# A change to a kernel

A Trainium2 kernel in raw Bass for eight cores. Each change is traced through the code before it is run; then its result is given, and at the end why.

## The inputs

From the reference program:

~~~python
D_MODEL = 2048
BATCH = 4
SEQ = 2048
DEPTH = 2
DEC_BATCH = 128
DEC_SEQ = 1
D_MIX_A = D_MODEL // 2
A_HEADS = 8
A_HEAD_DIM = D_MIX_A // A_HEADS
CHUNK = 128
D_MIX_B = D_MODEL // 2
POOL_WINDOWS = (2, 4, 8, 16)
POOL_GROUPS = 4
POOL_GROUP_DIM = D_MIX_B // POOL_GROUPS
POOL_BUF = 15
D_MIX_C = D_MODEL // 2
CONV_WIDTH = 31
CONV_BUF = CONV_WIDTH - 1
N_BRANCH = 3
N_IN = 2 * D_MIX_A + D_MIX_B + 2 * D_MIX_C + N_BRANCH * D_MODEL
D_FF = ((8 * D_MODEL // 3 + 255) // 256) * 256
LN_EPS = 1e-5
def setup_inputs(seed: int = 0) -> dict:
    key = jax.random.key(seed)
    ks = jax.random.split(key, 26)
    beta = (8.0 * DEPTH) ** -0.25
    def nrm(k, shape, scale):
        return jax.random.normal(k, shape, jnp.float32) * scale
    def gain(k, shape):
        return 1.0 + nrm(k, shape, 0.02)
    L = DEPTH
    return {
        "x_prompt": nrm(ks[0], (BATCH, SEQ, D_MODEL), 1.0),
        "x_sample": nrm(ks[1], (DEC_BATCH, DEC_SEQ, D_MODEL), 1.0),
        "state_pool": nrm(ks[2], (L, DEC_BATCH, POOL_BUF, D_MIX_B), 1.0),
        "state_conv": nrm(ks[3], (L, DEC_BATCH, CONV_BUF, D_MIX_C), 1.0),
        "w_in": nrm(ks[4], (L, D_MODEL, N_IN), D_MODEL ** -0.5),
        "b_in": nrm(ks[5], (L, N_IN), 0.02),
        "a_ln_g": gain(ks[6], (L, D_MIX_A)),
        "a_ln_b": nrm(ks[7], (L, D_MIX_A), 0.02),
        "a_ws": nrm(ks[8], (L, A_HEADS, CHUNK, CHUNK), 0.5 * CHUNK ** -0.5),
        "a_bs": 1.0 + nrm(ks[9], (L, A_HEADS, CHUNK), 0.1),
        "w_a_out": nrm(ks[10], (L, D_MIX_A, D_MODEL), beta * D_MIX_A ** -0.5),
        "b_w_group": nrm(ks[11], (L, POOL_GROUPS, POOL_GROUP_DIM, POOL_GROUP_DIM), POOL_GROUP_DIM ** -0.5),
        "b_scale": 1.0 + nrm(ks[12], (L, D_MIX_B), 0.1),
        "w_b_out": nrm(ks[13], (L, D_MIX_B, D_MODEL), beta * D_MIX_B ** -0.5),
        "c_w_dw": nrm(ks[14], (L, CONV_WIDTH, D_MIX_C), CONV_WIDTH ** -0.5),
        "c_b_dw": nrm(ks[15], (L, D_MIX_C), 0.02),
        "c_ln_g": gain(ks[16], (L, D_MIX_C)),
        "c_ln_b": nrm(ks[17], (L, D_MIX_C), 0.02),
        "w_c_out": nrm(ks[18], (L, D_MIX_C, D_MODEL), beta * D_MIX_C ** -0.5),
        "w_out": nrm(ks[19], (L, D_MODEL, D_MODEL), beta * D_MODEL ** -0.5),
        "ln1_g": gain(ks[20], (L, D_MODEL)),
        "ln1_b": nrm(ks[21], (L, D_MODEL), 0.02),
        "w_ffn_up": nrm(ks[22], (L, D_MODEL, 2 * D_FF), D_MODEL ** -0.5),
        "w_ffn_down": nrm(ks[23], (L, D_FF, D_MODEL), beta * D_FF ** -0.5),
        "ln2_g": gain(ks[24], (L, D_MODEL)),
        "ln2_b": nrm(ks[25], (L, D_MODEL), 0.02),
    }
~~~

## The kernel

This version passes the check below. Parts that the changes do not touch are left out, as marked.

~~~python
import numpy as np
from contextlib import ExitStack
import concourse.bass as bass
import concourse.mybir as mybir
from concourse.bass_utils import run_bass_kernel_spmd
F32 = mybir.dt.float32
BF16 = mybir.dt.bfloat16
AF = mybir.ActivationFunctionType
ALU = mybir.AluOpType
AX = mybir.AxisListType
D = 2048
NIN = 11264
# ... lines 13 to 28 left out
class Signal:
    def __init__(self, nc, stack, name, known):
        self.sem = stack.enter_context(nc.semaphore(name))
        self.name = name
        self.n = 0
        self.after = {}
        self.known = known
    def up(self, *key, by=1):
        self.n += by
        assert key not in self.after, (self.name, key)
        self.after[key] = self.n
        return by
    def at(self, *key):
        if self.known is None:
            return 1
        return self.known["sig", self.name][key]
# ... lines 45 to 48 left out
    def wait_ge(self, sig, value):
        if self.seen.get(sig.name, 0) < value:
            self.seen[sig.name] = value
            self.engine.wait_ge(sig.sem, value)
# ... lines 53 to 65 left out
        before = self.order[i - self.size] if i >= self.size else None
# ... lines 67 to 80 left out
        self.before = {}
# ... lines 82 to 86 left out
    def of(self, *key):
        return self.place[key]
    def give(self, sig, *key):
        assert key in self.place and key not in self.back, key
        self.back[key] = (sig, sig.n)
BB = (((0, 367), (367, 367), (734, 366)), ((0, 357), (357, 357), (714, 356)))
FB = (((0, 357), (357, 357), (714, 356)), ((0, 347), (347, 347), (694, 346)))
QB = (((0, 352), (352, 351), (703, 351)), ((30, 342), (372, 341), (713, 341)))
WIDTH = (1070, 1040)
X_PIECES = BB[0] + ((COL_F, 68),)
THIRDS = ((0, 16), (16, 16), (32, 12))
START_F = ((0, 0), (1, 0), (0, 1), (1, 1), (2, 0), (2, 1), (0, 2), (1, 2), (2, 2))
START_C = (("c", 0, 0), ("c", 1, 0), ("c", 0, 1), ("c", 1, 1), ("b", 0, 0), ("b", 0, 1), ("c", 0, 2), ("c", 1, 2), ("b", 0, 2))
BRANCHES = (1, 2, 0)
HALO_V = 9
def rows_of(l, t):
    return 128 if t < 8 else WIDTH[l] - NP
def v_tiles(l):
    return [(8, COL_S, 16)] + ([(HALO_V, COL_H, 128)] if l == 0 else []) + [(t, t * 128, 128) for t in range(8)]
def panel_loads():
    for l in range(DEPTH):
        for key in (("c", 0), ("c", 1), ("b", 0), ("c", 2), ("c", 3), ("c", 4), ("b", 1), ("c", 5), ("b", 2), ("c", 6),
                    ("c", 7), ("b", 3)):
            yield (l,) + key
        yield from rest_of_layer(l)
def panel_releases():
    for l in range(DEPTH):
        for key in (("c", 0), ("c", 1), ("c", 2), ("b", 0), ("c", 3), ("b", 1), ("c", 4), ("c", 5), ("b", 2), ("c", 6),
                    ("c", 7), ("b", 3)):
            yield (l,) + key
# ... lines 117 to 147 left out
PACKED = packed_panels()
def emit(nc, known):
    def din(name, shape):
        return nc.dram_tensor(name, list(shape), F32, kind="ExternalInput").ap()
    def dout(name, shape):
        return nc.dram_tensor(name, list(shape), F32, kind="ExternalOutput").ap()
# ... lines 154 to 183 left out
    gkeep = [nc.dram_tensor(f"gkeep{i}", [128, 1088], BF16, kind="Internal").ap() for i in range(2)]
    xkeep = nc.dram_tensor("xkeep", [WIDTH[0], D], F32, kind="Internal").ap()
    with ExitStack() as st:
        def sb(name, shape, dt=F32):
            return st.enter_context(nc.sbuf_tensor(name, list(shape), dt))
# ... lines 189 to 205 left out
        stats = [sb(f"stats{i}", [128, 32]) for i in range(10)]
# ... lines 207 to 213 left out
        ps = [st.enter_context(nc.psum_tensor(f"ps{i}", [128, 512], F32)) for i in range(8)]
        psb = [p.bitcast(BF16) for p in ps]
# ... lines 216 to 228 left out
        glu = [part(xf_, i * 2176, [128, 1088], BF16) for i in range(2)]
# ... lines 230 to 232 left out
        shifted = part(xf_, A3, [128, 4, 1082], BF16)
# ... lines 234 to 249 left out
        vbf = part(xf_, A3, [128, 10, 1024], BF16)
# ... lines 251 to 268 left out
        def spread(ap, *dims):
            return bass.AP(ap.tensor, ap.offset, [list(ap.ap[0])] + [list(d) for d in dims])
# ... lines 271 to 282 left out
        xst = [signal(f"x{t}_stored") for t in range(9)]
# ... lines 284 to 288 left out
        full = signal("psum_full")
# ... lines 290 to 298 left out
        vb = signal("vbf_made")
# ... lines 300 to 306 left out
        glx = signal("glu_made")
        dg = signal("taps_made")
        wdl = signal("taps_loaded")
        gst = [signal(f"glu{i}_stored") for i in range(2)]
        shl = [signal(f"glu{i}_shifted") for i in range(2)]
        cv = signal("conv_made")
# ... lines 313 to 344 left out
        def _(pe):
# ... lines 346 to 365 left out
            def matmuls(Wv, K, o0, src, c0, n, *key):
                b = open_bank(*key)
                for k in range(K):
                    ins = pe.matmul(ps[b][:, 0:n], lhsT=Wv[:, k, o0:o0 + 128], rhs=src[:, k, c0:c0 + n],
                                    start=k == 0, stop=k == K - 1)
                ins.then_inc(full.sem, full.up(*key))
            def transposes(l, at, t):
                R = rows_of(0 if at == "in" else l, t)
# ... lines 374 to 397 left out
            def conv_pe(l, ch):
                W.wait_ge(dg, dg.at(l, ch))
                W.wait_ge(shl[ch % 2], shl[ch % 2].at(l, ch, 3))
                for i, (q0, n) in enumerate(QB[l]):
                    b = open_bank("cv", l, ch, i)
                    for m in range(8):
                        for g in range(4):
                            ins = pe.matmul(ps[b][32 * g:32 * g + 32, 0:n], lhsT=tapw[ch % 2][:, g * 8 + m, :],
                                            rhs=shifted[:, g, q0 + 4 * m:q0 + 4 * m + n],
                                            start=m == 0, stop=m == 7, tile_position=(0, 32 * g))
                    ins.then_inc(full.sem, full.up("cv", l, ch, i))
            def pool_mix(l, g):
                W.wait_ge(wgl, wgl.at(l, 3))
                W.wait_ge(pl, pl.at(l, 2 * g + 1))
                for dd in range(2):
                    for i, (c0, n) in enumerate(FB[l]):
                        matmuls(WG[:, 2 * g:2 * g + 2, :], 2, dd * 128, pooled, c0, n, "bm", l, 2 * g + dd, i)
            def branches_cb(l):
# ... lines 416 to 434 left out
                for ch in range(2, 8):
                    for i in range(3):
                        c_block(l, ch, i)
                    if ch % 2:
                        pool_mix(l, ch // 2 - 1)
                    if ch == 7:
                        conv_pe(l, 5)
                    for i in range(3):
                        b_block(l, ch - 1, i)
                    if ch < 7:
                        conv_pe(l, ch - 2)
                conv_pe(l, 6)
# ... lines 447 to 453 stand in the diff
                W.wait_ge(cas, cas.at(l, 7))
                for kind, src in (("sum", csum), ("sumsq", csq)):
                    b = open_bank(kind, l, j)
                    pe.matmul(ps[b][:, 0:n], lhsT=ones32[:, :], rhs=src[:, c0:c0 + n], start=True,
                              stop=True).then_inc(full.sem, full.up(kind, l, j))
            def v_tile(l, at, c0, R):
                for hh in range(2):
                    b = open_bank("v", l, at, hh)
                    pe.matmul(ps[b][0:R, 0:512], lhsT=sel[:, hh, 0:R], rhs=row[:, 0:512], start=True, stop=False)
                    for k in range(16):
                        need_panel(l, "v", hh, k // 8)
                        ins = pe.matmul(ps[b][0:R, 0:512], lhsT=xT[:, k, c0:c0 + R],
                                        rhs=panel(8, 512, l, "v", hh, k // 8)[:, k % 8, :], start=False, stop=k == 15)
                    ins.then_inc(full.sem, full.up("v", l, at, hh))
            def u_panel(l, p):
                need_panel(l, "u", p)
                for cc in range(2):
                    for i, (c0, n) in enumerate(FB[l]):
                        matmuls(panel(16, 256, l, "u", p), 16, cc * 128, xT, c0, n, "u", l, p * 2 + cc, i)
                slots.give(full, l, "u", p)
            def mix(l, h):
                for a in range(2):
                    b = open_bank("mix", l, h, a)
                    bias = spread(row[:, h % 4 * 128:h % 4 * 128 + 128], [0, 4], [1, 128])
                    pe.matmul(ps[b][:, 0:512].rearrange("p (a b) -> p a b", b=128), lhsT=sel[:, 2 + h // 4, :], rhs=bias,
                              start=True, stop=False)
                    for tt in range(4):
                        W.wait_ge(lnd, lnd.at(l, "v", a * 4 + tt))
                        ins = pe.matmul(ps[b][:, tt * 128:tt * 128 + 128], lhsT=vbf[:, a * 4 + tt, h * 128:(h + 1) * 128],
                                        rhs=wmT[:, h, :], start=False, stop=tt == 3)
                    ins.then_inc(full.sem, full.up("mix", l, h, a))
            def mix_tail(l):
                W.wait_ge(vb, vb.at(l, 8))
                W.wait_ge(lnd, lnd.at(l, "v", 7))
                for hh in range(2):
                    b = open_bank("mix_s", l, hh)
                    pe.matmul(ps[b][:, 0:64].rearrange("p (a b) -> p a b", b=16), lhsT=sel[:, 2 + hh, :],
                              rhs=spread(row[:, 0:512], [128, 4], [0, 16]), start=True, stop=False)
                    for h4 in range(4):
                        h = hh * 4 + h4
                        ins = pe.matmul(ps[b][:, h4 * 16:h4 * 16 + 16], lhsT=vbf[0:16, 8, h * 128:(h + 1) * 128],
                                        rhs=wdg[:, h, :], start=False, stop=h4 == 3)
                    ins.then_inc(full.sem, full.up("mix_s", l, hh))
                for hh in range(2 if l == 0 else 0):
                    b = open_bank("mix_h", l, hh)
                    pe.matmul(ps[b][:, 0:120].rearrange("p (a b) -> p a b", b=30), lhsT=sel[:, 2 + hh, :],
                              rhs=spread(row[:, 98:512], [128, 4], [1, 30]), start=True, stop=False)
                    for h4 in range(4):
                        h = hh * 4 + h4
                        ins = pe.matmul(ps[b][:, h4 * 30:h4 * 30 + 30], lhsT=vbf[:, HALO_V, h * 128:(h + 1) * 128],
                                        rhs=wmH[:, h, :], start=False, stop=h4 == 3)
                    ins.then_inc(full.sem, full.up("mix_h", l, hh))
            def rows_out(l, src, n, kind):
                for half in range(2):
                    b = open_bank("rows", l, kind, half)
                    for c4 in range(4):
                        ins = pe.transpose(ps[b][0:n, c4 * 128:(c4 + 1) * 128], src[:, half * 4 + c4, :], ident[:, :])
                    ins.then_inc(full.sem, full.up("rows", l, kind, half))
            def branch_a(l):
                W.wait_ge(sell, sell.at("all"))
                W.wait_ge(mixw, mixw.at(l))
                need_xT(l, "in", 0, NTOK if l == 0 else WIDTH[0])
# ... lines 516 to 521 stand in the diff
                    for kh in range(2):
                        slots.give(full, l, "v", hh, kh)
                u_panel(l, 0)
                u_panel(l, 1)
                mix(l, 0)
                mix(l, 1)
                u_panel(l, 2)
                mix(l, 2)
                mix(l, 3)
                u_panel(l, 3)
                mix(l, 4)
                mix(l, 5)
                W.wait_ge(glx, glx.at(l, 7))
# ... lines 535 to 540 left out
            def merge(l):
                for dp in range(8):
                    for bi in BRANCHES:
                        src = (uT, bmix, cact)[bi]
                        for cc in range(2):
                            for i, (c0, n) in enumerate(FB[l]):
# ... lines 547 to 551 left out
                                elif bi == 1:
# ... lines 553 to 555 left out
                                matmuls(panel(8, 256, l, "br", dp, bi), 8, cc * 128, src, c0, n, "br", l, dp, bi, cc, i)
                        slots.give(full, l, "gate", dp, bi)
                        slots.give(full, l, "br", dp, bi)
            def out_tile(l, db, t):
                R = rows_of(l, t)
                b = open_bank("out", l, db, t)
                for k in range(16):
                    need_panel(l, "out", db, k // 8)
                    ins = pe.matmul(ps[b][0:R, 0:512], lhsT=merged[:, k, t * 128:t * 128 + R],
# ... lines 565 to 569 left out
            def down_tile(l, j, db, t):
                R = rows_of(l, t)
                f0, nf = THIRDS[j]
                b = open_bank("fd", l, j, db, t)
                for k in range(nf):
# ... lines 575 to 577 left out
                    ins = pe.matmul(ps[b][0:R, 0:512], lhsT=hT[:, k, t * 128:t * 128 + R],
# ... lines 579 to 636 left out
        def _(act):
            W = Waiter(act)
            def cast_x(l, at, t):
                order = (at, t) == ("mid", 0) or (at, t) == ("in", 0)
                R = rows_of(0 if at == "in" else l, t)
# ... lines 642 to 644 left out
                elif at == "mid":
# ... lines 646 to 649 left out
            def evict_xT(l, at, t):
                R = rows_of(0 if at == "in" else l, t)
                for half in range(2):
                    W.wait_ge(full, full.at("tr", l, at, t, half))
                    src = psb[banks.of("tr", l, at, t, half)][:, 0:1024].rearrange("p (k c) -> p k c", c=128)[:, :, 0:R]
                    act.copy(out=xT[:, half * 8:half * 8 + 8, t * 128:t * 128 + R],
                             in_=src).then_inc(xTs.sem, xTs.up(l, at, t, half))
                    banks.give(xTs, "tr", l, at, t, half)
            def std(l, at, t):
                R = rows_of(l, t) if at != "v" else 16 if t == 8 else 128
                W.wait_ge(st_, st_.at(l, at, t))
                act.activation(out=stats[t][0:R, 26:27], in_=stats[t][0:R, 25:26], func=AF.Sqrt, bias=epsT[0:R, 0:1],
                               scale=1.0).then_inc(sq_.sem, sq_.up(l, at, t))
            def sigmoid(func, bias, n, *key):
# ... lines 664 to 667 left out
                b = ps[banks.of(*key)][:, 0:n]
# ... lines 669 to 676 left out
            def hb_evict(l, ch, i):
# ... lines 678 to 683 left out
                elif l:
                    for t in (2, 3):
                        W.wait_ge(xst[t], xst[t].at(0))
                b = ps[banks.of("hb", l, ch, i)]
# ... lines 688 to 700 left out
                    ins.then_inc(hb.sem, hb.up(l, ch, i))
                banks.give(hb, "hb", l, ch, i)
            def conv_evict(l, ch):
                bias = PV(l, PV_CBD + ch)
                W.wait_ge(sts, sts.at(l))
                for i, (q0, n) in enumerate(QB[l]):
                    W.wait_ge(full, full.at("cv", l, ch, i))
                    b = ps[banks.of("cv", l, ch, i)]
                    m = 30 if q0 == 0 else 0
                    if m:
                        act.activation(out=conv[:, ch, COL_H:COL_E], in_=b[:, 0:30], func=AF.Identity, bias=bias, scale=1.0)
                    act.activation(out=conv[:, ch, q0 + m - 30:q0 + n - 30], in_=b[:, m:n], func=AF.Identity, bias=bias,
# ... lines 713 to 718 stand in the diff
                    for t in (4, 5, 6):
                        W.wait_ge(xst[t], xst[t].at(0))
                for dd in range(2):
                    ch = 2 * g + dd
                    for i, (c0, n) in enumerate(FB[l]):
                        W.wait_ge(full, full.at("bm", l, ch, i))
                        act.activation(out=bmix[:, ch, c0:c0 + n], in_=ps[banks.of("bm", l, ch, i)][:, 0:n], func=AF.Identity,
                                       scale=PV(l, PV_BSC + ch)).then_inc(bm.sem, bm.up(l, ch, i))
                        banks.give(bm, "bm", l, ch, i)
            def branches_cb(l):
                if l == 0:
                    for what, ch, i in START_C:
                        (c_gate if what == "c" else hb_evict)(l, ch, i)
                else:
# ... lines 733 to 739 left out
                    cast_x(l, "in", 5)
                    evict_xT(l, "in", 5)
                    c_gate(l, 0, 1)
                    cast_x(l, "in", 6)
                    c_gate(l, 1, 1)
                    evict_xT(l, "in", 6)
                    cast_x(l, "in", 7)
                    evict_xT(l, "in", 7)
                    hb_evict(l, 0, 0)
                    cast_x(l, "in", 8)
                    hb_evict(l, 0, 1)
                    evict_xT(l, "in", 8)
# ... lines 752 to 760 stand in the diff
                        conv_evict(l, 5)
                    for i in range(3):
# ... lines 763 to 773 stand in the diff
                    if n >= 2:
                        W.wait_ge(lnd, lnd.at(l, "v", v_tiles(l)[n - 2][0]))
                    if n == 2:
                        W.wait_ge(vb, vb.at(l, 8))
                        W.wait_ge(vstored, vstored.at(l))
                    act.activation(out=vraw[n % 2][0:R, hh * 512:hh * 512 + 512], in_=ps[banks.of("v", l, at, hh)][0:R, 0:512],
                                   func=AF.Gelu).then_inc(vr.sem, vr.up(l, at, hh))
                    banks.give(vr, "v", l, at, hh)
            def conv_square(l, ch):
                W.wait_ge(cv, cv.at(l, ch, 2))
                W.wait_ge(cvs, cvs.at(l, ch))
                if ch >= 2:
                    W.wait_ge(cas, cas.at(l, ch - 1))
                elif l:
                    for t in (7, 8):
                        W.wait_ge(xst[t], xst[t].at(0))
# ... lines 790 to 796 left out
            def conv_silu(l, j):
                c0, n = FB[l][j]
                W.wait_ge(pl, pl.at(l, 7))
                for ch in range(8):
                    W.wait_ge(cn, cn.at(l, j, ch))
                    act.activation(out=cact[:, ch, c0:c0 + n], in_=conv[:, ch, c0:c0 + n], func=AF.Silu, bias=PV(l, PV_CLB + ch),
                                   scale=PV(l, PV_CLG + ch)).then_inc(ca.sem, ca.up(l, j, ch))
            def gelu_u(l, p):
                for cc in range(2):
                    ch = p * 2 + cc
                    for i, (c0, n) in enumerate(FB[l]):
                        W.wait_ge(full, full.at("u", l, ch, i))
                        act.activation(out=uT[:, ch, c0:c0 + n], in_=ps[banks.of("u", l, ch, i)][:, 0:n], func=AF.Gelu,
                                       bias=PV(l, PV_BIN + ch), scale=1.0).then_inc(us.sem, us.up(l, ch, i))
                        banks.give(us, "u", l, ch, i)
            def copy_rows(l, n, i, kind):
                W.wait_ge(ca, ca.at(l, 2, 7))
                for half in range(2):
                    W.wait_ge(full, full.at("rows", l, kind, half))
                    act.copy(out=rowbuf[i][0:n, half * 512:half * 512 + 512],
                             in_=ps[banks.of("rows", l, kind, half)][0:n, 0:512]).then_inc(tev.sem, tev.up(l, kind, half))
                    banks.give(tev, "rows", l, kind, half)
            def branch_a(l):
# ... lines 820 to 836 stand in the diff
                W.wait_ge(cn, cn.at(l, 2, 7))
                for dp in range(8):
                    for bi in BRANCHES:
                        for cc in range(2):
                            for i, (c0, n) in enumerate(FB[l]):
                                sigmoid(AF.Sigmoid, PV(l, PV_BIN + 40 + bi * 16 + dp * 2 + cc), n, "gate", l, dp, bi, cc, i)
            def f_gate(l, f, i):
                sigmoid(AF.Silu, None, FB[l][i][1], "fg", l, f, i)
            def norm_start(l, kind, nl, at):
                std(l, kind, 0)
                std(l, kind, 1)
                cast_x(nl, at, 0)
# ... lines 849 to 898 left out
        def _(dve):
# ... lines 900 to 903 left out
            def ln_stats(l, at, t, R, pieces):
                s = stats[t]
# ... lines 906 to 908 left out
            def ln_mean(l, at, t, R, n):
                s = stats[t]
                dve.bn_aggr(out=s[0:R, 24:26], in_=s[0:R, 0:n * 6]).then_inc(st_.sem, st_.up(l, at, t))
            def ln_scale(l, at, t, R, src, g):
                s = stats[t]
                W.wait_ge(sq_, sq_.at(l, at, t))
                dve.reciprocal(out=s[0:R, 26:27], in_=s[0:R, 26:27]).then_inc(step.sem, step.up(step.n))
                stepped(dve.scalar_tensor_tensor(out=src, in0=src, scalar=s[0:R, 24:25], in1=g, op0=ALU.subtract, op1=ALU.mult))
            def ln_row(l, at, t):
                R = rows_of(l, t)
# ... lines 919 to 923 left out
                dve.scalar_tensor_tensor(out=xs, in0=xs, scalar=stats[t][0:R, 26:27], in1=slotf[slots.of(l, "ln", i + 1)][0:R, 0:D],
# ... lines 925 to 928 left out
            def evict_x(l, at, t, db, first, sig, *key):
                R = rows_of(l, t)
                W.wait_ge(full, full.at(*key))
                xs = x[0:R, t, db * 512:(db + 1) * 512]
                p = ps[banks.of(*key)][0:R, 0:512]
# ... lines 934 to 939 left out
            def x_stats(l, at, t, dbs, sig):
                R = rows_of(l, t)
# ... lines 942 to 958 left out
            def states(l):
# ... lines 960 to 962 left out
                if l:
                    for t in (3, 4):
                        W.wait_ge(xst[t], xst[t].at(0))
# ... lines 966 to 980 left out
            def glu_block(l, ch, i):
                c0, n = BB[l][i]
                g = gsig[(gs.at("cg", l, ch, i) - 1) % 3]
                G = glu[ch % 2]
# ... lines 985 to 987 left out
                if ch >= 2:
                    W.wait_ge(gst[ch % 2], gst[ch % 2].at(l, ch - 2))
                elif l:
                    W.wait_ge(xst[0], xst[0].at(0))
                p = ps[banks.of("cval", l, ch, i)]
# ... lines 993 to 1006 left out
                if i == 2:
                    lo = 0 if l == 0 else 30
                    W.wait_ge(gx, gx.n)
                    dve.tensor_scalar(out=G[:, lo:60], in0=G[:, lo:60], scalar1=mask[:, 0:1], scalar2=None,
                                      op0=ALU.mult).then_inc(glx.sem, glx.up(l, ch))
            def conv_sample(l, ch):
                W.wait_ge(sts, sts.at(l))
                W.wait_ge(glx, glx.at(l, ch))
                dve.scalar_tensor_tensor(out=conv[:, ch, COL_S:COL_H], in0=gtail[:, ch, 30:46], scalar=PV(l, PV_WDW + ch * 31 + 30),
                                         in1=convS[:, ch, :], op0=ALU.mult, op1=ALU.add).then_inc(cvs.sem, cvs.up(l, ch))
            def taps(l, ch):
                W.wait_ge(wdl, wdl.at(l))
                if ch >= 2:
                    W.wait_ge(full, full.at("cv", l, ch - 2, 2))
# ... lines 1021 to 1023 left out
            def pad_glu(l):
                if l:
                    W.wait_ge(xst[0], xst[0].at(0))
                for i in range(2):
                    ins = dve.memset(glu[i][:, 1084:1088], 0.0)
                stepped(ins)
            def pool_windows(l, ch):
                B = hbx[ch % 2]
                g = ch // 2
                w = POOL_W[g]
                lo = 0 if l == 0 else 30
                W.wait_ge(hb, hb.at(l, ch))
                if ch >= 2:
                    W.wait_ge(full, full.at("bm", l, 2 * g - 1, 2))
                elif l:
                    for t in (1, 2, 4):
                        W.wait_ge(xst[t], xst[t].at(0))
                stepped(dve.tensor_scalar(out=B[:, lo:45], in0=B[:, lo:45], scalar1=mask[:, 0:1], scalar2=None, op0=ALU.mult))
                cur = B
                off = lo
                for sh, dst in [(1, ptA), (2, ptB), (4, ptA), (8, ptB)][:g + 1]:
                    no = off + sh
                    stepped(dve.tensor_tensor(out=dst[:, no:1069], in0=cur[:, no:1069], in1=cur[:, off:1069 - sh], op=ALU.add))
                    cur = dst
                    off = no
                P = pooled[:, ch % 2, :]
                if l == 0:
                    dve.scalar_tensor_tensor(out=P[:, COL_H:COL_E], in0=cur[:, 15:45], scalar=1.0 / w, in1=B[:, 15:45],
                                             op0=ALU.mult, op1=ALU.subtract)
                dve.scalar_tensor_tensor(out=P[:, 16:NP], in0=cur[:, 61:1069], scalar=1.0 / w, in1=B[:, 61:1069],
                                         op0=ALU.mult, op1=ALU.subtract)
                stepped(dve.tensor_tensor(out=cur[:, 45:61], in0=cur[:, 45:61], in1=invc[:, g * 16:g * 16 + 16], op=ALU.mult))
                dve.tensor_tensor(out=P[:, 0:16], in0=cur[:, 45:61], in1=B[:, 45:61], op=ALU.subtract)
                W.wait_ge(sts, sts.at(l))
                hnew = hbtail[:, ch, 15:31]
                stepped(dve.tensor_tensor(out=poolS[:, ch, :], in0=poolS[:, ch, :], in1=hnew, op=ALU.add))
                dve.scalar_tensor_tensor(out=P[:, COL_S:COL_H], in0=poolS[:, ch, :], scalar=1.0 / w, in1=hnew, op0=ALU.mult,
                                         op1=ALU.subtract).then_inc(pl.sem, pl.up(l, ch))
                W.wait_ge(pl, pl.n)
            def branches_cb(l):
# ... lines 1064 to 1080 left out
                states(l)
                mix_weights(l)
                conv_sample(l, 0)
                conv_sample(l, 1)
                for ch in range(2, 8):
                    taps(l, ch - 2)
                    pool_windows(l, ch - 2)
                    for i in range(3):
                        glu_block(l, ch, i)
                    conv_sample(l, ch)
                    if ch >= 3:
                        conv_sums(l, ch - 3)
                taps(l, 6)
# ... lines 1094 to 1101 stand in the diff
                    W.wait_ge(vr, vr.at(l, at, hh))
                    ins = ln_stats(l, "v", at, R, [(hh, vraw[n % 2][0:R, hh * 512:hh * 512 + 512])])
                stepped(ins)
                ln_mean(l, "v", at, R, 2)
            def v_norm(l, n, at, R):
                src = vraw[n % 2][0:R, :]
                W.wait_ge(vgl, vgl.at(l))
                ln_scale(l, "v", at, R, src, vgb[0:R, 0, :])
                ins = dve.scalar_tensor_tensor(out=src if at == 8 else vbf[0:R, at, :], in0=src, scalar=stats[at][0:R, 26:27],
                                               in1=vgb[0:R, 1, :], op0=ALU.mult, op1=ALU.add)
                ins.then_inc(lnd.sem, lnd.up(l, "v", at))
                if at == 8:
                    W.wait_ge(lnd, lnd.n)
                    dve.tensor_copy(out=vbf[0:R, 8, :], in_=src).then_inc(vb.sem, vb.up(l, 8))
            def conv_sums(l, ch):
                N = WIDTH[l]
                W.wait_ge(sqs, sqs.at(l, ch))
                W.wait_ge(cas, cas.n)
                if ch == 1:
                    if l:
                        for t in (7, 8):
                            W.wait_ge(xst[t], xst[t].at(0))
                    dve.tensor_tensor(out=csum[:, 0:N], in0=conv[:, 0, 0:N], in1=conv[:, 1, 0:N], op=ALU.add)
                elif ch > 1:
                    dve.tensor_tensor(out=csum[:, 0:N], in0=csum[:, 0:N], in1=conv[:, ch, 0:N], op=ALU.add)
                if ch:
                    dve.tensor_tensor(out=csq[:, 0:N], in0=csq[:, 0:N], in1=sqbuf[:, 0:N],
                                      op=ALU.add).then_inc(cas.sem, cas.up(l, ch))
            def conv_mean(l, j):
                n = FB[l][j][1]
                mb, rb = meanb[j][:, 0:n], rstdb[j][:, 0:n]
                W.wait_ge(full, full.at("sum", l, j))
                stepped(dve.tensor_scalar(out=mb, in0=ps[banks.of("sum", l, j)][:, 0:n], scalar1=1.0 / 1024,
# ... lines 1135 to 1138 left out
                dve.scalar_tensor_tensor(out=rb, in0=ps[banks.of("sumsq", l, j)][:, 0:n], scalar=1.0 / 1024,
                                         in1=rb, op0=ALU.mult, op1=ALU.subtract).then_inc(var.sem, var.up(l, j))
                banks.give(var, "sumsq", l, j)
            def conv_norm(l, j):
                c0, n = FB[l][j]
                mb, rb = meanb[j][:, 0:n], rstdb[j][:, 0:n]
                for ch in range(8):
                    c = conv[:, ch, c0:c0 + n]
                    ins = dve.tensor_tensor(out=c, in0=c, in1=mb, op=ALU.subtract)
                    ins.then_inc(step.sem, step.up("c", l, j, ch))
                W.wait_ge(cstd, cstd.at(l, j))
                stepped(dve.reciprocal(out=rb, in_=rb))
                for ch in range(8):
                    c = conv[:, ch, c0:c0 + n]
                    dve.tensor_tensor(out=c, in0=c, in1=rb, op=ALU.mult).then_inc(cn.sem, cn.up(l, j, ch))
                W.wait_ge(cn, cn.n)
            def mix_evict(l, h):
                for i in range(3):
                    W.wait_ge(us, us.at(l, h, i))
                for a in range(2):
                    W.wait_ge(full, full.at("mix", l, h, a))
                    dst = uT[:, h, a * 512:a * 512 + 512]
                    dve.tensor_tensor(out=dst, in0=ps[banks.of("mix", l, h, a)][:, 0:512], in1=dst,
                                      op=ALU.mult).then_inc(mx.sem, mx.up(l, h, a))
                    banks.give(mx, "mix", l, h, a)
            def mix_tail(l):
                for kind, c0, n in (("mix_s", COL_S, 16), ("mix_h", COL_H, 30))[:2 - l]:
                    for hh in range(2):
                        W.wait_ge(full, full.at(kind, l, hh))
                        dst = uT[:, hh * 4:hh * 4 + 4, c0:c0 + n]
                        src = ps[banks.of(kind, l, hh)][:, 0:4 * n].rearrange("p (h c) -> p h c", c=n)
                        dve.tensor_tensor(out=dst, in0=src, in1=dst, op=ALU.mult).then_inc(mx.sem, mx.up(l, kind, hh))
                        banks.give(mx, kind, l, hh)
            def branch_a(l):
                vt = v_tiles(l)
                if l:
                    for t in (6, 7, 8):
                        W.wait_ge(xst[t], xst[t].at(0))
                for n, (at, c0, R) in enumerate(vt):
# ... lines 1178 to 1189 stand in the diff
            def merge(l):
                for dp in range(8):
                    for bi in BRANCHES:
                        for cc in range(2):
                            for i, (c0, n) in enumerate(FB[l]):
                                key = (l, dp, bi, cc, i)
                                g = gsig[(gs.at("gate", *key) - 1) % 3][:, 0:n]
                                W.wait_ge(gs, gs.at("gate", *key))
                                W.wait_ge(full, full.at("br", *key))
                                p = ps[banks.of("br", *key)][:, 0:n]
                                ma = macc[:, cc, c0:c0 + n]
                                if bi == 1:
# ... lines 1202 to 1228 left out
            def f_mult(l, f, i):
# ... lines 1230 to 1234 left out
                dve.tensor_tensor(out=hT[:, f - f0, c0:c0 + n], in0=ps[banks.of("fu", l, f, i)][:, 0:n], in1=g,
# ... lines 1236 to 1287 left out
        def _(pool):
# ... lines 1289 to 1301 left out
            def xT_piece(i):
                c0, n = X_PIECES[i]
                pool.dma_start(out=xT[:, :, c0:c0 + n], in_=xpc[i].rearrange("p (k n) -> p k n", n=n)).then_inc(xTl[i].sem, xTl[i].up("all", by=16))
            for key in panel_loads():
# ... lines 1306 to 1315 left out
                if key == (0, "b", 0):
                    xT_piece(3)
                    pool.dma_start(out=sel[:, :, :], in_=seld).then_inc(sell.sem, sell.up("all", by=16))
                if key == (1, "fd", 2, 0, 1):
                    W.wait_ge(full, full.at("fu", 1, 43, 2))
                    for n in range(6):
                        src = wpk[1, PACKED["fd", 2, 1 + n // 2, n % 2]][:, 0:3072]
                        pool.dma_start(out=ends[:, n * 3072:n * 3072 + 3072], in_=src).then_inc(endl[n].sem, endl[n].up("all", by=16))
                if key[1:] == ("c", 3):
                    if key[0]:
                        W.wait_ge(full, full.at("tr", 1, "in", 8, 1))
                    for g in range(4):
                        pool.dma_start(out=WG[:, 2 * g:2 * g + 2, :], in_=b_wg[key[0], g].rearrange("(c p) d -> p c d", p=128)
                                       ).then_inc(wgl.sem, wgl.up(key[0], g, by=16))
        @block.sync
        def _(sp):
            W = Waiter(sp)
            def mix_consts(l):
                if l:
                    W.wait_ge(xb, xb.at(l, "in", 5))
                    for t in (4, 5):
                        W.wait_ge(xst[t], xst[t].at(0))
                sp.dma_start(out=awf, in_=awsT[l].rearrange("p (h i) -> p h i", i=128)).then_inc(lc.sem, lc.up(l, 0, by=16))
                sp.dma_start(out=caus, in_=causd).then_inc(lc.sem, lc.up(l, 1, by=16))
                sp.dma_start(out=awH, in_=awsHd[l].rearrange("p (h i) -> p h i", i=30)).then_inc(lc.sem, lc.up(l, 2, by=16))
                sp.dma_start(out=causH, in_=causHd).then_inc(lc.sem, lc.up(l, 3, by=16))
                sp.dma_start(out=w00, in_=aw00[l].partition_broadcast(128)).then_inc(lc.sem, lc.up(l, 4, by=16))
                sp.dma_start(out=rst, in_=rowst[l]).then_inc(lc.sem, lc.up(l, 5, by=16))
            def load_states(l):
                if l:
                    W.wait_ge(xf, xf.at("fd", 0, 2, 3, 8))
                sp.dma_start(out=spool, in_=st_poolT[l].rearrange("p c b k -> p (c b k)")).then_inc(sld.sem, sld.up(l, 0, by=16))
                sp.dma_start(out=sconv, in_=st_convT[l].rearrange("p c b k -> p (c b k)")).then_inc(sld.sem, sld.up(l, 1, by=16))
            def store_rows(l):
                for half in range(2):
                    cols = slice(half * 512, half * 512 + 512)
                    W.wait_ge(tev, tev.at(l, "c", half))
                    sp.dma_start(out=o_conv_p[l][:, cols], in_=rowbuf[0][0:30, cols]).then_inc(rows.sem, rows.up(l, "cp", half, by=16))
                    sp.dma_start(out=o_conv_s[l][:, 29, cols], in_=rowbuf[0][30:46, cols]
                                 ).then_inc(rows.sem, rows.up(l, "cn", half, by=16))
                for half in range(2):
                    cols = slice(half * 512, half * 512 + 512)
                    W.wait_ge(tev, tev.at(l, "b", half))
# ... lines 1359 to 1381 stand in the diff
            sp.dma_start(out=mask[:], in_=maskd).then_inc(cst.sem, cst.up(2, by=16))
            sp.dma_start(out=invc[:], in_=invcd).then_inc(cst.sem, cst.up("all", by=16))
            for l in range(DEPTH):
                if l:
                    W.wait_ge(xst[1], xst[1].at(0))
                sp.dma_start(out=wdw4, in_=wdw4d[l]).then_inc(wdl.sem, wdl.up(l, by=16))
                if l == 0:
# ... lines 1389 to 1396 stand in the diff
                sp.dma_start(out=o_conv_s[l][:, 0:29, :], in_=st_conv[l][:, 1:30, :]).then_inc(moved.sem, moved.up("conv", l, by=16))
                W.wait_ge(lnd, lnd.at(l, "v", 8))
                sp.dma_start(out=o_v_s[l], in_=vraw[0][0:16, :]).then_inc(vstored.sem, vstored.up(l, by=16))
                store_rows(l)
                W.wait_ge(gx, gx.at("br", l, 7, 0, 1, 2))
                for t in range(9):
                    R = rows_of(l, t)
                    src = xkeep if l else xin
                    if l:
                        W.wait_ge(xst[t], xst[t].at(0))
                    sp.dma_start(out=x[0:R, t, :], in_=src[t * 128:t * 128 + R, :]).then_inc(xld[t].sem, xld[t].up(l, by=16))
                for t in range(9):
                    R = rows_of(l, t)
                    W.wait_ge(lnd, lnd.at(l, "ln2", t))
                    dst = xkeep[t * 128:t * 128 + R, :] if l == 0 else ys if t == 8 else yp[t * 128:t * 128 + 128, :]
                    sp.dma_start(out=dst, in_=x[0:R, t, :]).then_inc(xst[t].sem, xst[t].up(l, by=16))
            for t in range(9):
                W.wait_ge(xst[t], xst[t].at(1))
# ... lines 1415 to 1421 left out
def build_program():
    known = None
    for _ in range(2):
        nc = bass.Bass("TRN2", target_bir_lowering=False)
# ... lines 1426 to 1428 left out
def _prep_inputs(inp):
# ... lines 1430 to 1432 left out
    sp = f(inp["state_pool"])
# ... lines 1434 to 1478 left out
    for l in range(L):
        for key, i in PACKED.items():
# ... lines 1481 to 1483 left out
            elif kind == "f":
                p = [lay(w_up[l], 0, D, at[0] * 128, 128), lay(w_up[l], 0, D, DFF + at[0] * 128, 128)]
            elif kind == "b":
                p = [lay(w_in[l], 0, D, 2048 + at[0] * 256, 256)]
            elif kind == "v":
                p = [lay(w_in[l], at[1] * 1024, 1024, 1024 + at[0] * 512, 512)]
            elif kind == "u":
                p = [lay(w_in[l], 0, D, at[0] * 256, 256)]
            elif kind == "gate":
                p = [lay(w_in[l], 0, D, 5120 + at[1] * 2048 + at[0] * 256, 256)]
            elif kind == "br":
                p = [lay(w_br[at[1]][l], 0, 1024, at[0] * 256, 256)]
            elif kind == "out":
# ... lines 1497 to 1504 left out
    for c in range(NCORES):
# ... lines 1506 to 1511 left out
        stp = sp[:, c * 16:(c + 1) * 16].reshape(L, 16, 15, 8, 128).transpose(0, 4, 3, 1, 2)
# ... lines 1513 to 1515 left out
        for gq, w in enumerate(POOL_W):
            for tt in range(16):
                cntv = float(w) if half == 1 else float(min(tt + 1, w))
                invc[:, gq * 16 + tt] = 1.0 / cntv
# ... lines 1520 to 1522 left out
        m.update({"xin": xin, "mask": mask, "invc": invc,
                  "st_poolT": np.ascontiguousarray(stp), "st_convT": np.ascontiguousarray(stc),
                  "st_pool": np.ascontiguousarray(sp[:, c * 16:(c + 1) * 16]),
# ... lines 1526 to 1528 left out
def kernel(**inputs):
# ... lines 1530 to 1534 left out
    R = res.results
# ... lines 1536 to 1554 left out
~~~

## The check

Each version is built for the chip and then run in the instruction-level simulator with its race detector on. The run must end, and the outputs must be finite and agree with the reference within bounds. A version can fail by a data race, a semaphore race, a deadlock, NaN or inf, wrong values, a read of memory that it has not written, or a refusal by the build. The simulator fills memory that was never written with NaN and refuses most reads of bytes that still belong to an earlier tile.

## Change 1, to the kernel above

~~~diff
--- before.py
+++ after.py
@@ -447,7 +447,6 @@
                 for i in range(3):
                     b_block(l, 7, i)
                 conv_pe(l, 7)
-                pool_mix(l, 3)
             def conv_stats(l, j):
                 c0, n = FB[l][j]
                 W.wait_ge(consts, consts.at("eps"))
@@ -516,6 +515,8 @@
                 for i, (at, c0, R) in enumerate(v_tiles(l)):
                     v_tile(l, at, c0, R)
                     if i == 0:
+                        pool_mix(l, 3)
+                    if i == 2:
                         for j in range(3):
                             conv_stats(l, j)
                 for hh in range(2):
@@ -713,6 +714,26 @@
                                    scale=1.0).then_inc(cv.sem, cv.up(l, ch, i))
                     banks.give(cv, "cv", l, ch, i)
                 conv_square(l, ch)
+            def keep_glu(l, ch):
+                i = ch % 2
+                lo = 30 * l
+                W.wait_ge(glx, glx.at(l, ch))
+                if ch >= 2:
+                    W.wait_ge(shl[i], shl[i].at(l, ch - 2, 3))
+                elif l:
+                    W.wait_ge(shl[i], shl[i].at(0, 6 + i, 3))
+                act.dma_start(out=gkeep[i][:, lo:1088], in_=glu[i][:, lo:1088]).then_inc(gst[i].sem, gst[i].up(l, ch, by=16))
+            def shift_glu(l, ch):
+                i = ch % 2
+                W.wait_ge(gst[i], gst[i].at(l, ch))
+                if ch:
+                    W.wait_ge(full, full.at("cv", l, ch - 1, 2))
+                elif l:
+                    for t in (6, 7, 8):
+                        W.wait_ge(xst[t], xst[t].at(0))
+                for s in range(4):
+                    src = bass.AP(gkeep[i].tensor, gkeep[i].offset + s, [[1088, 32], [32 * 1088, 4], [1, 1082]])
+                    act.dma_start(out=shifted[32 * s:32 * s + 32, :, :], in_=src).then_inc(shl[i].sem, shl[i].up(l, ch, s, by=16))
             def pool_mix_evict(l, g):
                 W.wait_ge(mixw, mixw.at(l))
                 if l:
@@ -752,9 +773,13 @@
                     c_gate(l, 0, 2)
                     c_gate(l, 1, 2)
                     hb_evict(l, 0, 2)
+                keep_glu(l, 0)
+                keep_glu(l, 1)
                 for ch in range(2, 8):
                     for i in range(3):
                         c_gate(l, ch, i)
+                    if ch == 2:
+                        shift_glu(l, 0)
                     if ch % 2:
                         pool_mix_evict(l, ch // 2 - 1)
                     if ch == 7:
@@ -763,11 +788,13 @@
                         hb_evict(l, ch - 1, i)
                     if ch < 7:
                         conv_evict(l, ch - 2)
+                    shift_glu(l, ch - 1)
+                    keep_glu(l, ch)
                 conv_evict(l, 6)
+                shift_glu(l, 7)
                 for i in range(3):
                     hb_evict(l, 7, i)
                 conv_evict(l, 7)
-                pool_mix_evict(l, 3)
             def gelu_v(l, n, at, R):
                 for hh in range(2):
                     W.wait_ge(full, full.at("v", l, at, hh))
@@ -820,17 +847,19 @@
                 vt = v_tiles(l)
                 for n, (at, c0, R) in enumerate(vt):
                     gelu_v(l, n, at, R)
+                    if n == 0:
+                        pool_mix_evict(l, 3)
                     if n:
                         std(l, "v", vt[n - 1][0])
-                    if n == 1:
+                    if n == 3:
                         for j in range(3):
                             conv_std(l, j)
-                    if n in (4, 6, 8):
-                        conv_silu(l, n // 2 - 2)
                 std(l, "v", 7)
                 W.wait_ge(lnd, lnd.at(l, "v", 7))
                 for p in range(4):
                     gelu_u(l, p)
+                    if p < 3:
+                        conv_silu(l, p)
                 copy_rows(l, 46, 0, "c")
                 copy_rows(l, 31, 1, "b")
             def merge(l):
@@ -1094,8 +1123,8 @@
                 taps(l, 7)
                 pool_windows(l, 6)
                 conv_sums(l, 5)
+                pool_windows(l, 7)
                 conv_sums(l, 6)
-                pool_windows(l, 7)
                 conv_sums(l, 7)
             def v_stats(l, n, at, R):
                 for hh in range(2):
@@ -1178,12 +1207,12 @@
                     v_stats(l, n, at, R)
                     if n:
                         v_norm(l, n - 1, vt[n - 1][0], vt[n - 1][2])
-                    if n == 0:
+                    if n == 2:
                         for j in range(3):
                             conv_mean(l, j)
-                    if n in (3, 5, 7):
-                        conv_norm(l, n // 2 - 1)
                 v_norm(l, len(vt) - 1, 7, 128)
+                for j in range(3):
+                    conv_norm(l, j)
                 for h in range(8):
                     mix_evict(l, h)
                 mix_tail(l)
@@ -1359,23 +1388,6 @@
                     sp.dma_start(out=o_pool_p[l][:, cols], in_=rowbuf[1][0:15, cols]).then_inc(rows.sem, rows.up(l, "pp", half, by=16))
                     sp.dma_start(out=o_pool_s[l][:, 14, cols], in_=rowbuf[1][15:31, cols]
                                  ).then_inc(rows.sem, rows.up(l, "all" if half else "pn", by=16))
-            def shift_glu(l, ch):
-                i = ch % 2
-                W.wait_ge(glx, glx.at(l, ch))
-                if ch >= 2:
-                    W.wait_ge(shl[i], shl[i].at(l, ch - 2, 3))
-                elif l:
-                    W.wait_ge(shl[i], shl[i].n)
-                    for t in (6, 7, 8):
-                        W.wait_ge(xst[t], xst[t].at(0))
-                lo = 30 * l
-                sp.dma_start(out=gkeep[i][:, lo:1088], in_=glu[i][:, lo:1088]).then_inc(gst[i].sem, gst[i].up(l, ch, by=16))
-                W.wait_ge(gst[i], gst[i].at(l, ch))
-                if ch:
-                    W.wait_ge(full, full.at("cv", l, ch - 1, 2))
-                for s in range(4):
-                    src = bass.AP(gkeep[i].tensor, gkeep[i].offset + s, [[1088, 32], [32 * 1088, 4], [1, 1082]])
-                    sp.dma_start(out=shifted[32 * s:32 * s + 32, :, :], in_=src).then_inc(shl[i].sem, shl[i].up(l, ch, s, by=16))
             sp.dma_start(out=ident4[:], in_=ident4d).then_inc(cst.sem, cst.up("id4", by=16))
             sp.dma_start(out=pv[:], in_=pvec.rearrange("l p n -> p l n")).then_inc(cst.sem, cst.up(0, by=16))
             sp.dma_start(out=ident[:], in_=identd).then_inc(cst.sem, cst.up(1, by=16))
@@ -1389,8 +1401,6 @@
                     W.wait_ge(xTl[2], xTl[2].at("all"))
                 load_states(l)
                 mix_consts(l)
-                for ch in range(8):
-                    shift_glu(l, ch)
                 W.wait_ge(full, full.at("bm", l, 7, 2))
                 sp.dma_start(out=vgb, in_=rowv[l].partition_broadcast(128)).then_inc(vgl.sem, vgl.up(l, by=16))
                 sp.dma_start(out=o_pool_s[l][:, 0:14, :], in_=st_pool[l][:, 1:15, :]).then_inc(moved.sem, moved.up("pool", l, by=16))
~~~

### Trace

1. Hunks in order.
   - PE `branches_cb`: drops the last `pool_mix(l, 3)`.
   - PE `branch_a`: `pool_mix(l, 3)` now follows v tile 0. `conv_stats`, which reads `csum` and `csq`, moves from i == 0 to i == 2.
   - ACT: gains `keep_glu` and `shift_glu`. Buffers are `glu`, `gkeep`, `shifted`; semaphores are `gst`, `shl`.
   - ACT `branches_cb`: calls to both are interleaved; `pool_mix_evict(l, 3)` leaves.
   - ACT `branch_a`: `pool_mix_evict(l, 3)` at n == 0, `conv_std` at n == 3, `conv_silu` after `gelu_u`.
   - DVE: `pool_windows(l, 7)` now precedes `conv_sums(l, 6)`.
   - DVE `branch_a`: `conv_mean` moves from n == 0 to n == 2; `conv_norm` moves after all v norms.
   - SP: loses `shift_glu` and its calls.

2. Can the ACT DMAs deadlock?
   - First trips: `keep_glu(0)` and `keep_glu(1)` need `glx` of channels 0 and 1, whose gates were emitted earlier. `shift_glu(0)` comes before `conv_evict(0)`, so `conv_pe(0)` gets its `shl`.
   - Trip ch = 4: `conv_evict(2)` waits `cas(1)` through `conv_square`. DVE reaches `conv_sums(1)` at the end of its ch = 4 trip, which needs only c_gate 4 and `gst` of channel 2; both come earlier on ACT.
   - Trip ch = 7: `conv_evict(5)` needs `shl(5)`, from `shift_glu(5)` at the end of trip 6, and `cas(4)`, from DVE after `glu_block(7)`. The gates for channel 7 are already done. Then `shift_glu(6)`, `keep_glu(7)`, `conv_evict(6)`, `shift_glu(7)`, `hb_evict(7)`, `conv_evict(7)` run.
   - DVE's `pool_windows(7)` needs `hb(7)`, which ACT makes before `conv_evict(7)` needs `cas(6)`. `conv_evict(6)` needs only `cas(5)`, which DVE gives before `pool_windows(7)`. No cycle appears.

3. Are the DMA bytes and semaphores ordered?
   - `keep_glu` waits `glx`, then `shl` of ch-2 at s = 3, so the old reads of `gkeep` have landed. `shift_glu` waits `gst` of its own channel and `cv` of ch-1, so PE has finished with `shifted`.
   - Each `shl` batch adds 64. The next batch on that semaphore follows `full` of `cv` ch+1, which follows PE's wait on the earlier batch.
   - The Trainium skill's DMA page allows no order between DMAs on one queue and treats the full semaphore count as completion. These waits use full counts.
   - The largest read offset is 3 + 1081 = 1084, inside 1088. For l = 1 the removed `shl[i].n` becomes `shl[i].at(0, 6 + i, 3)`, the same value.

4. Does SP lose an ordering? It still waits `full.at("bm", l, 7, 2)` before filling `vgb`. PE issues that group after every conv, and each conv waited `shl`, so the later x loads stay behind the glu reads.

5. Does v tile 0 now outrun `pool_windows(7)`? `gelu_v` at n = 0 follows `conv_evict(7)`, whose square waits `cas(6)`. The swapped DVE hunk puts that increment after `pool_windows(7)`, which ends in `W.wait_ge(pl, pl.n)`. The pool scratch is therefore finished. The PE read of `pooled` is still open then; the placement of `vraw` is left out, so nothing is concluded.

6. PSUM banks in `branch_a`, counted from the bank of the first v group as 0: v0 uses 0-1, bm 2-7, v1 0-1, v2 2-3, the six sums 4,5,6,7,0,1, v3 2-3. ACT evicts v0, then bm, then v1 and v2; DVE frees the sums. `conv_std` at n = 3 follows `conv_mean` at n = 2. No stall results.

7. Are `csum` and `csq` still intact when PE reads them at i == 2?
   - Before, DVE ran `conv_mean` at n = 0, waiting on `full` for the sums, before any `v_norm`. Every read of `csum` and `csq` was therefore complete before the first `vbf` write.
   - Now DVE runs `v_norm` of tile 8 at n = 1, writing `vbf[0:R, 8, :]`. At n = 2 it runs the next `v_norm`, which for l = 0 writes slot 9. Only then comes `conv_mean`.
   - `v_norm(0)` depends on `std` after `gelu_v` of tile 1. PE reads the sums after v tile 2. Nothing makes tile 8's norm wait for those matmuls.

8. Do these buffers share bytes?
   - `vbf` and `shifted` both start at `A3` of `xf_`. `vbf` is 10*1024*2 = 20480 bytes; `shifted` is 4*1082*2 = 8656.
   - The offset definitions of `csum` and `csq` are left out, but their l = 1 guards wait `xst[7]` and `xst[8]`, so they lie over x tiles 7 and 8. One x tile is 8192 bytes, so those are bytes 57344 to 73728.
   - The `vbf` guard is tiles 6, 7, 8, and `bmix` is guarded by 4, 5, 6. That puts A3 at 49152 or higher, and the end of `vbf` at 69632 or higher. At most 4096 bytes of tile 8 remain above it.
   - A sum row of 1070 fp32 is 4280 bytes, so neither buffer fits there whole.
   - Both live beside `shifted`, so they start at A3+8656 or later. Slot 8 starts at A3+16384. The gap is 7728 bytes, and the two need 8560.
   - At least one of them therefore reaches into slot 8 or 9, if `xf_` is exactly x and the guards are tight.

9. Is there another order between that write and the read? The sum groups wait on `cas(7)` and on banks freed by bm and v1 evictions. All of those ACT instructions precede `std` of tile 8, so none follows `v_norm(0)`. For slot 9, `v_norm(1)` follows v tile 2's Gelu, and that is not completion of the sum matmuls. The accesses are unordered.

10. Remaining places. `conv_norm` after all v norms, and `conv_silu` for p = 0, 1, 2, pair up: DVE needs only `cstd` from ACT n = 3, then feeds `cn`. `mix_evict` follows on DVE, and PE's mix banks wait on that without blocking ACT's u work. `copy_rows` still waits `ca(2, 7)`.

11. Weighing. The DMA move and the waits hold. The fault expected is DVE's `vbf` slot 8 or 9 write against PE's read of `csum` or `csq`, since the `conv_mean` ordering that kept them apart is gone. The race detector should report it in layer 0, before any value comparison. The doubt is the hidden offsets, inferred from guards and sizes.

Verdict before the run: it fails with a data race (chance of passing: 29 in 100).

### Result

The version failed with a data race.

~~~text
RaceCondition: Single-core race (core 0)
READ(x) without proper synchronization with prior op WRITE(x) which is DVE instruction #218, but this READ is only synchronized with DVE instructions through #208.
Prior Instruction I-31264 : DVE TensorCopy out=[dt.bfloat16@x_set+33872:[[36864, 16], [1, 1024]]] in=[dt.float32@x_set:[[18432, 16], [1, 1024]]]  update:S[vbf_made]++1
Current Instruction I-2291 :  PE Matmult out=[dt.float32@ps3_set:[[512, 128], [1, 356]]] in=[dt.float32@x_set+16788:[[18432, 128], [1, 356]], dt.float32@ones32_set:[[128, 128], [1, 128]]] start_tensor_calc=True stop_tensor_calc=True tile_size=(128, 128) tile_position=(0, 0)  update:S[psum_full]++1
~~~

## Trying a fix

Steps 7 to 9 found it. The prior WRITE, `DVE TensorCopy` at bf16 `x_set+33872`, is `v_norm` filling `vbf` slot 8; the READ at `x_set+16788`, 356 wide, is the last third of a sum row. Slot 8 needs a wait for the `sumsq` group of third 2.

~~~diff
--- before.py
+++ after.py
@@ -1142,4 +1142,5 @@
                 if at == 8:
                     W.wait_ge(lnd, lnd.n)
+                    W.wait_ge(full, full.at("sumsq", l, 2))
                     dve.tensor_copy(out=vbf[0:R, 8, :], in_=src).then_inc(vb.sem, vb.up(l, 8))
             def conv_sums(l, ch):
~~~

The copy now follows all six sum matmuls, in both layers. The risk is a cycle: PE reaches them after v tile 2, whose banks and the sums' banks ACT frees by n == 1, before its n == 2 wait for `vb`. `cas(7)` precedes `branch_a` on DVE. Slots 9 and 0 lie off the read rows, and later slots follow `conv_mean`. The message puts `vraw[0]` at byte 0, over `glu`, whose reads ACT awaited. Left-out offsets remain the doubt. Chance of passing: 86 in 100.

The patched version passed the check.

The pass bears out the wait as a cure in the simulator; the patched version was not run on a chip. The try names `sumsq` without saying that this rests on left-out offsets; were the row `csum`, the wait would still cover it, since PE issues `sum` first. The wait gives up overlap: DVE's copy, and through `vb` ACT's Gelu at n == 2, now stand behind v tile 2 and the sum matmuls.

## Why change 1 failed

The deciding rule, which the race report states for this pair: bytes that one engine reads and another rewrites need a wait between the two, whichever comes first. Before the change `conv_mean` at `if n == 0:` supplied it, since it waited on `full` for the sums before the first `v_norm`. The wait for `sum` is printed; that for `sumsq` must stand in the lines left out of `conv_mean`, so that half is inferred.

A chip is exposed too: the engines run independently by the Trainium skill's page "Trainium Architecture — The Big Picture", so the copy can replace partial sums (not run).

The trace in hindsight. Steps 7 to 9 decided it. Step 8 rested on inferred offsets; the message settles them: A3 = 67744 - 16384 = 51360, inside its bound, and the buffer ends 832 bytes into slot 8. Slot 9 starts at 69792, past that buffer's end.

False: step 2, "needs only c_gate 4 and `gst` of channel 2". That DVE trip also waits `sqs` of channel 1, `hb` of channel 2, `bm` of channel 1 and `cv` of channel 0. Step 2 also says "`conv_evict(6)` needs only `cas(5)`"; it also waits `full` for `cv` 6 and `cvs` 6. Neither creates the failure. Step 10's "without blocking ACT's u work" is too strong: with eight banks in rotation the last two groups of `u_panel(l, 2)` reuse the banks of `mix(l, 0)`, so ACT's `gelu_u` waits there for DVE's `mix_evict`, though no cycle follows. The patched version's pass bears out, for the simulator only, that the moved DMAs make no deadlock.

To carry over. When a consumer's wait is moved later past writes into a shared region, list which writes that wait used to hold back and compare their byte ranges with the reads still open.
